# A change to a kernel

A Trainium2 kernel in Tile for eight cores. Each change is traced through the code before it is run; then its result is given, and at the end why.

## The inputs

From the reference program:

~~~python
D_MODEL = 1024
BATCH = 1
SEQ = 256
DEPTH = 2
CHUNK = 64
Q_BLOCK = 128
A_HEADS = 8
A_HEAD_DIM = 64
IDX_HEADS = 4
IDX_DIM = 64
TOPK_MAX = 256
B_HEADS = 4
B_HEAD_DIM = 64
C_HEADS = 8
C_HEAD_DIM = 64
REL_BUCKETS = 32
REL_MAX_DIST = 128
D_FF = 2816
N_EXPERTS = 8
TOP_K_EXPERTS = 2
D_FF_EXPERT = 3584
EPS = 1e-6
SUBLN_EPS = 1e-5
A_WIDTH = A_HEADS * A_HEAD_DIM
B_WIDTH = B_HEADS * 2 * B_HEAD_DIM
C_WIDTH = C_HEADS * C_HEAD_DIM
BRANCH_WIDTHS = (A_WIDTH, B_WIDTH, C_WIDTH)
MIX_WIDTH = A_WIDTH + B_WIDTH + C_WIDTH
N_BRANCHES = 3
IN_SIZES = (A_WIDTH, A_WIDTH, A_WIDTH,
            IDX_HEADS * IDX_DIM, IDX_DIM, IDX_HEADS,
            B_WIDTH, B_WIDTH, B_WIDTH,
            C_WIDTH, C_WIDTH, C_WIDTH,
            N_BRANCHES * D_MODEL)
IN_WIDTH = sum(IN_SIZES)
N_DENSE = (DEPTH + 1) // 2
N_MOE = DEPTH // 2
kernel_name = "hybrid_dsa_diff_stickbreak_moe_block"
_drawn_inputs = setup_float32
def setup_float32(seed: int = 0) -> dict:
    key = jax.random.key(0)
    ks = jax.random.split(key, 24)
    nrm = jax.random.normal
    f32 = jnp.float32
    w_br = jnp.concatenate(
        [nrm(ks[7 + j], (DEPTH, w, D_MODEL), f32) * w ** -0.5 for j, w in enumerate(BRANCH_WIDTHS)],
        axis=1)
    return {
        "x": nrm(ks[0], (BATCH, SEQ, D_MODEL), f32),
        "c": nrm(ks[1], (BATCH, D_MODEL), f32),
        "w_ada": nrm(ks[2], (DEPTH, D_MODEL, 6 * D_MODEL), f32) * 0.5 * D_MODEL ** -0.5,
        "b_ada": nrm(ks[3], (DEPTH, 6 * D_MODEL), f32) * 0.02,
        "norm1_g": 1.0 + 0.02 * nrm(ks[4], (DEPTH, D_MODEL), f32),
        "norm2_g": 1.0 + 0.02 * nrm(ks[5], (DEPTH, D_MODEL), f32),
        "w_in": nrm(ks[6], (DEPTH, D_MODEL, IN_WIDTH), f32) * D_MODEL ** -0.5,
        "w_br": w_br,
        "w_out": nrm(ks[10], (DEPTH, D_MODEL, D_MODEL), f32) * D_MODEL ** -0.5,
        "rel_bias": nrm(ks[11], (REL_BUCKETS, A_HEADS + B_HEADS), f32) * 0.5,
        "lam_params": nrm(ks[12], (DEPTH, 4, B_HEAD_DIM), f32) * 0.1,
        "subln_g": 1.0 + 0.02 * nrm(ks[13], (DEPTH, 2 * B_HEAD_DIM), f32),
        "ffn_w1": nrm(ks[14], (N_DENSE, D_MODEL, D_FF), f32) * D_MODEL ** -0.5,
        "ffn_w3": nrm(ks[15], (N_DENSE, D_MODEL, D_FF), f32) * D_MODEL ** -0.5,
        "ffn_w2": nrm(ks[16], (N_DENSE, D_FF, D_MODEL), f32) * D_FF ** -0.5,
        "router_w": nrm(ks[17], (N_MOE, D_MODEL, N_EXPERTS), f32) * D_MODEL ** -0.5,
        "router_b": nrm(ks[18], (N_MOE, N_EXPERTS), f32) * 0.01,
        "moe_w1": nrm(ks[19], (N_MOE, N_EXPERTS, D_MODEL, D_FF_EXPERT), f32) * D_MODEL ** -0.5,
        "moe_w3": nrm(ks[20], (N_MOE, N_EXPERTS, D_MODEL, D_FF_EXPERT), f32) * D_MODEL ** -0.5,
        "moe_w2": nrm(ks[21], (N_MOE, N_EXPERTS, D_FF_EXPERT, D_MODEL), f32) * D_FF_EXPERT ** -0.5,
        "final_g": 1.0 + 0.02 * nrm(ks[22], (D_MODEL,), f32),
    }
def setup_float32(seed=0):
    import zlib
    import numpy as np
    out = dict(_drawn_inputs(seed))
    spreads = {}
    factors = {'norm1_g': 4.492,
     'norm2_g': 2.927,
     'lam_params': 3.734,
     'subln_g': 7.828,
     'router_b': 23.502,
     'final_g': 7.994}
    for name, (base, spread) in spreads.items():
        noise = np.random.default_rng([zlib.crc32(name.encode()), seed]).standard_normal(out[name].shape)
        drawn = base * np.exp(spread * noise) if base else spread * noise
        out[name] = __import__('jax').numpy.asarray(drawn.astype(out[name].dtype))
    for name, factor in factors.items():
        out[name] = (out[name] * factor).astype(out[name].dtype)
    return out
def setup_inputs():
    return {k: jnp.asarray(v).astype(jnp.bfloat16) for k, v in setup_float32(0).items()}
~~~

## The kernel

This version passes the check below. Parts that the changes do not touch are left out, as marked.

~~~python
import math
import numpy as np
import ml_dtypes
import concourse.bass as bass
from concourse import mybir
from concourse.kernels.custom_comms.mesh import (
    tile_mesh_allgather_device,
    tile_mesh_alltoall_device,
)
DBG = None
ALL = [list(range(8))]
AX = ("core_a", "core_b", "hbm")
BF = mybir.dt.bfloat16
F16 = mybir.dt.float16
F32 = mybir.dt.float32
ACT = mybir.ActivationFunctionType
OP = mybir.AluOpType
X = mybir.AxisListType.X
NEG = -1.0e30
# ... lines 20 to 27 left out
QI, KI, WI, KA = (0, 0), (0, 256), (0, 320), (0, 324)
QCB, KCB, V0 = (2, 0), (2, 128), (2, 256)
# ... lines 30 to 41 left out
def _consts():
# ... lines 43 to 48 left out
    ident = np.eye(128, dtype=np.float32)
    anti = ident[::-1].copy()
# ... lines 51 to 53 left out
    key = np.arange(256)
    cm0 = np.where(i[:, None] < key[None, :], 0.0, NEG)
    cm1 = np.where(i[:, None] < i[None, :], 0.0, NEG)
# ... lines 57 to 62 left out
    tri = np.where(i[:, None] >= i[None, :], -1.0, 0.0)
# ... lines 64 to 68 left out
    lim = np.zeros((8, 258), np.float32)
# ... lines 70 to 74 left out
def kernel(tc, ins, outs):
    nc = tc.nc
    out = outs[0]
    V, S, T, G = nc.vector, nc.scalar, nc.tensor, nc.gpsimd
    cst = {k: nc.inline_tensor(v, name="cst_" + k) for k, v in _consts().items()}
    pid = nc.sync.partition_id()
    head = pid // 2
    vpid = nc.vector.partition_id()
    spid = nc.scalar.partition_id()
    shalf = spid % 2
# ... lines 85 to 91 left out
    with contextlib.ExitStack() as es:
        one = es.enter_context(tc.sbuf_pool(name="one", bufs=1))
        mw = es.enter_context(tc.sbuf_pool(name="mw", bufs=14))
        wk = es.enter_context(tc.sbuf_pool(name="wk", bufs=1))
        ps = es.enter_context(tc.psum_pool(name="ps", bufs=3))
        pt = es.enter_context(tc.psum_pool(name="pt", bufs=5))
        dr = es.enter_context(tc.tile_pool(name="dr", bufs=1, space=bass.MemoryType.DRAM))
        def psum(name):
            return ps.tile([128, 512], F32, tag="ps", name=name)
        def psa(name):
            return pt.tile([128, 512], F32, tag="pt", name=name)
        blob = one.tile([128, 2824], BF, name="blob")
        pack, bmask, cf = blob[:, 0:768], blob[:, 768:1280], blob[:, 1280:2824].bitcast(F32)
        vec = one.tile([54, 128], BF, name="vec")
        crow = one.tile([8, 128], BF, name="crow")
        xrow = one.tile([32, 1024], BF, name="xrow")
        lim = one.tile([128, 258], F32, name="lim")
        onehot = one.tile([32, 512], BF, name="onehot")
        relb = one.tile([32, 12], BF, name="relb")
        nc.scalar.dma_start(out=crow[:], in_=ins["c"][0].rearrange("(k m) -> k m", m=128))
        nc.sync.dma_start(out=blob[:, 0:128], in_=cst["blob"][:, 0:128])
        warm = one.tile([128, 1], F32, name="warm")
        G.memset(warm[:], 0.0)
        S.activation(warm[:], warm[:], ACT.Silu)
        G.dma_start(out=vec[0:12], in_=ins["b_ada"].rearrange("l (f m) -> (l f) m", m=128))
        G.dma_start(out=vec[12:28], in_=ins["norm1_g"].rearrange("l (k m) -> (l k) m", m=128))
        G.dma_start(out=vec[28:44], in_=ins["norm2_g"].rearrange("l (k m) -> (l k) m", m=128))
# ... lines 119 to 128 stand in the diff
        def slot(name, a, b):
            return mw.tile([128, a, b], BF, tag="mw", name=name)
        bulk = []
        SYNC = mybir.DependencyInfo(mybir.DependencyClass.Sync, mybir.DependencyReason.DATA)
        def load(dst, src):
            d = nc.sync.dma_start(out=dst, in_=src)
            if len(bulk) >= AHEAD:
                tc.add_manual_dep(d.ins, bulk[-AHEAD].ins.name, SYNC, reason="bulk loads leave the rings to the exchanges")
            bulk.append(d)
        def load_k(dst, src, parts=1):
            n = 8 // parts
            for q in range(parts):
                load(dst[:, q * n:q * n + n, :], src[:, q * n:q * n + n, :])
        def load_ada(l):
            src = ins["w_ada"][l].rearrange("(k p) n -> p k n", p=128)
# ... lines 144 to 146 left out
        def load_in(l):
            src = ins["w_in"][l].rearrange("(k p) n -> p k n", p=128)
            w = win[l] = [slot(f"win{l}_{i}", 8, 512) for i in range(3)] + [slot(f"win{l}_3", 8, 384)]
            for ti, dst, off, n, idx in ((0, 0, 1536, 324, None), (0, 324, 512, 128, head), (1, 0, 0, 512, None),
                                         (2, 256, 1024, 64, pid), (2, 320, 4420, 64, pid), (2, 384, 2884, 128, head),
                                         (2, 0, 3396, 64, pid), (2, 64, 1860, 64, pid), (2, 128, 3908, 64, pid), (2, 192, 2372, 64, pid),
                                         (3, 0, 4932, 384, pid)):
                s = src[:, :, off:off + n] if idx is None else src[:, :, bass.ds(idx * n + off, n)]
                load_k(w[ti][:, :, dst:dst + n], s, 4 if n > 128 else n // 64)
        def load_br(l):
            t = [slot(f"wb{l}_{j}", 4, 1024) for j in range(3)]
            o = [slot(f"wo{l}_{j}", 4, 1024) for j in range(2)]
            wx[l] = (t, o)
            for dst, src in zip((t[2], t[1], t[0], o[0], o[1]), (ins["w_br"][l, 1024:], ins["w_br"][l, 512:1024], ins["w_br"][l, 0:512],
                                                                 ins["w_out"][l, 0:512], ins["w_out"][l, 512:])):
# ... lines 162 to 168 stand in the diff
        fw2 = slot("fw2", 3, 1024)
        load_k(fw1, ins["ffn_w1"][0].rearrange("(k p) n -> p k n", p=128), 4)
        load_k(fw3, ins["ffn_w3"][0].rearrange("(k p) n -> p k n", p=128), 4)
        for b in range(2):
            load(fw2[:, b, :], ins["ffn_w2"][0, 128 * b:128 * b + 128])
# ... lines 174 to 184 stand in the diff
        def load_moe(n, i):
            if n == "moe_w2":
                t = slot(f"{n}_{i}", 4, 1024)
                for q in range(4):
                    load(t[:, q, :], moe_src[n][(4 * i + q) * 128:(4 * i + q + 1) * 128, :])
                return t
            t = slot(f"{n}_{i}", 8, 512)
            src = moe_src[n][:, i * 512:(i + 1) * 512].rearrange("(k p) n -> p k n", p=128)
            for q in range(4):
                load(t[:, 2 * q:2 * q + 2, :], src[:, 2 * q:2 * q + 2, :])
            return t
        moe1 = [(load_moe("moe_w1", i), load_moe("moe_w3", i)) for i in range(7)]
# ... lines 197 to 204 stand in the diff
        G.memset(eps5[:], 1e-5)
        cps = ps.tile([128, 8], BF, tag="ps", name="cpsum")
        T.transpose(cps[:], crow[:], ident[0:8, 0:8])
        sc_c = one.tile([128, 8, 2], BF, name="sc_c")
        csil = one.tile([128, 8], F32, name="csil")
        S.activation(csil[:], cps[:], ACT.Silu)
        logexp()
        V.tensor_copy(sc_c[:, :, 0], csil[:])
        V.tensor_tensor(sc_c[:, :, 1], csil[:], sc_c[:, :, 0], OP.subtract)
        vps = ps.tile([128, 54], BF, tag="ps", name="vps")
        T.transpose(vps[:], vec[:], ident[0:54, 0:54])
        vt = one.tile([128, 54], F32, name="vt")
# ... lines 217 to 220 left out
        sub = [vt[:, 52:53], vt[:, 53:54]]
        def ada_mm(l):
            p = psum("ada")
            mine = one.tile([128, 6], F32, name=f"mine{l}")
            for f in range(6):
                for k in range(8):
                    T.matmul(p[:, 2 * f:2 * f + 2], lhsT=ada[l][f // 4][:, k, f % 4 * 128:f % 4 * 128 + 128], rhs=sc_c[:, k, :], start=k == 0, stop=k == 7)
            pv = p[:, 0:12].rearrange("p (j t) -> p j t", t=2)
            V.tensor_tensor(mine[:], pv[:, :, 0], vt[:, 6 * l:6 * l + 6], OP.add)
            V.tensor_tensor(mine[:], pv[:, :, 1], mine[:], OP.add)
            g = modt[l]
            for j in range(6):
                mod[6 * l + j] = g[:].rearrange("p r f -> p (r f)")[:, 8 * j:8 * j + 8]
            return mine
        modt = [one.tile([128, 8, 6], F32, name=f"mod{l}") for l in range(2)]
        mod = {}
        xt = one.tile([128, 8, 32], F32, name="xt")
        xps = ps.tile([128, 8, 32], BF, tag="ps", name="xps")
        for k in range(8):
            T.transpose(xps[:, k, :], xrow[:, k * 128:(k + 1) * 128], ident[0:32, 0:32])
        V.tensor_copy(xt[:], xps[:])
        fps = psum("fps")
        T.matmul(fps[0:12, :], lhsT=relb[:], rhs=onehot[:], start=True, stop=True)
        fsb = one.tile([12, 512], BF, name="fsb")
        V.tensor_copy(fsb[:], fps[0:12, :])
        fdr = dr.tile([12, 512], BF, name="fdr")
        nc.scalar.dma_start(out=fdr[:], in_=fsb[:])
        biasA = one.tile([128, 2, 256], BF, name="biasA")
        biasB = one.tile([128, 2, 256], BF, name="biasB")
        def skew(dst, row, start, n):
            src = fdr[bass.ds(row, 1), bass.ds(start, 256)]
            nc.scalar.dma_start(out=dst, in_=bass.AP(src.tensor, src.offset, [[1, n], [1, 256]]))
        for hh in range(8):
# ... lines 254 to 273 stand in the diff
            return ap8.unsqueeze(2).to_broadcast([128, 8, 32])
        def rms():
            sq = wk.tile([128, 8, 32], F32, tag="y0", name="sq")
            V.tensor_tensor(sq[:], xt[:], xt[:], OP.mult)
            sqs = wk.tile([128, 32], F32, name="sqs")
            V.tensor_reduce(sqs[:], sq[:].rearrange("p k t -> p t k"), axis=X, op=OP.add)
            sp = psum("sp")
            T.matmul(sp[:, 0:32], lhsT=mones, rhs=sqs[:], start=True, stop=True)
            r = wk.tile([128, 32], F32, name="rstd")
            S.activation(r[:], sp[:, 0:32], ACT.Ln, scale=-1.0 / 1024, bias=eps6[:])
            S.activation(r[:], r[:], ACT.Exp, scale=-0.5)
            return r[:].unsqueeze(1).to_broadcast([128, 8, 32])
        @contextlib.contextmanager
        def exchange(*tiles):
            with tc.collective(replica_groups=ALL, shared_outs=[t[:] for t in tiles], sems=len(tiles)) as cc:
                sems = iter(cc.sems)
                def send(tile_, src, pattern=None, dst=None):
                    sem = next(sems)
                    kw = {"repeat": pattern} if pattern else {"rearrange": "R P S F -> S P R F"}
                    inc = cc.remote_dma_broadcast_einops(tile_[:] if dst is None else dst, src, remote_sem=sem, **kw)
                    cc.wait_inc(sem, inc, acquire=[tile_[:]])
                yield send
        def pair(parts, x):
            V.tensor_copy(parts[0], x)
            if len(parts) == 2:
                V.tensor_tensor(parts[1], x, parts[0], OP.subtract)
        def norm_mod(gain, scl, shf, npr=2):
# ... lines 301 to 311 left out
            hg = [wk.tile([128, 8, 256], F16, name=f"hg{i}") for i in range(npr)]
# ... lines 313 to 318 left out
        def acc(out_, lhs, rhs, seq):
            for i, x in enumerate(seq):
                T.matmul(out_, lhsT=lhs(*x), rhs=rhs(*x), start=i == 0, stop=i == len(seq) - 1)
        def mixer(l):
            w = win[l]
            h, hb, hg = norm_mod(n1g[l], mod[6 * l + 1], mod[6 * l])
            dump(f"h{l}", h[:])
            KP = [(pr, k) for pr in range(2) for k in range(8)]
            NO = 2 if l == 0 else 1
            def proj(p, c, n, seq=KP):
                acc(p, lambda pr, k: w[c[0]][:, k, c[1]:c[1] + n], lambda pr, k: hg[pr][:, k, :], seq)
            p = psum("qi")
            for i in range(4):
                acc(p[0:64, i * 32:(i + 1) * 32], lambda pr, k: w[0][:, k, 64 * i:64 * i + 64], lambda pr, k: hb[pr][:, k, :], KP)
            acc(p[0:32, 128:132], lambda pr, k: hb[pr][:, k, :], lambda pr, k: w[0][:, k, 320:324], KP)
# ... lines 334 to 340 left out
            V.tensor_tensor(wi4[:], p[:, 132:136], h1hot, OP.mult)
            V.tensor_reduce(wi[:], wi4[:], axis=X, op=OP.add)
            p = psum("qa")
            for j in range(4):
                acc(p[:, j * 32:(j + 1) * 32], lambda pr, k: w[1][:, k, 128 * j:128 * j + 128], lambda pr, k: hb[pr][:, k, :], KP)
            for j in range(2):
                for i in range(2):
                    S.activation(qbd[64 * i:64 * i + 64, j:j + 3:2, (2 * j + i) * 32:(2 * j + i) * 32 + 32],
                                 p[64 * i:64 * i + 64, 0:128].rearrange("p (j t) -> p j t", t=32)[:, j:j + 3:2, :], ACT.Copy, scale=0.125)
            kag = wk.tile([128, 8, 128], F32, tag="x0", name="kag")
            vag = wk.tile([128, 2, 8, 64], F32, tag="x1", name="vag")
            crv = wk.tile([128, 8, 32], F32, name="crv")
# ... lines 353 to 376 stand in the diff
                V.tensor_tensor(sc[:], p[:, 0:256], lim[:, 0:256], OP.add)
                m8 = wk.tile([128, 8], F32, name="m8")
                for _ in range(8):
                    V.max(m8[:], sc[:])
# ... lines 381 to 401 stand in the diff
                T.matmul(z[:, 256:384], lhsT=kcb[0:64, 128:256], rhs=qcb[0:64, 128:256], start=True, stop=False)
                T.matmul(z[:, 256:384], lhsT=ident, rhs=cm1, start=False, stop=True)
                sp = wk.tile([128, 384], F32, tag="x7", name="sp")
# ... lines 405 to 425 stand in the diff
                for j in range(2):
                    proj(pg[:, 256 * j:256 * j + 256], (3, 128 * j), 128, GP)
                sa = psa("sa")
                for g in range(2):
                    for j in range(2):
# ... lines 431 to 449 stand in the diff
                e = wk.tile([128, 2, 256], F32, tag="x5", name="eA")
# ... lines 451 to 458 stand in the diff
                for i, (a, c, n) in enumerate(BLK):
                    V.tensor_scalar(eB[:, c:c + n], eB[:, c:c + n], smB[:, i:i + 1], None, OP.mult)
                V.reciprocal(sm[:], sm[:])
                for g in range(2):
                    V.tensor_scalar(e[:, g, :], e[:, g, :], sm[:, g:g + 1], None, OP.mult)
                pg2 = psum("g2")
                proj(pg2[:, 0:256], (3, 256), 128, GP)
                S.activation(gt[:, :, 2, :], pg2[:, 0:256].rearrange("p (s t) -> p s t", t=32), ACT.Exp, scale=-1.0)
                tpB = psa("tpB")
                T.transpose(tpB[:, 128:256], eB[:, 0:128], identf)
                T.transpose(tpB[:, 256:384], eB[:, 128:256], identf)
                T.transpose(tpB[:, 0:128], eB[:, 256:384], identf)
                pTb = wk.tile([128, 384], F32, name="pTb")
                V.tensor_copy(pTb[:], tpB[:, 0:384])
                tpA = psa("tpA")
                pTa = wk.tile([128, 2, 2, 128], F32, name="pTa")
                for g in range(2):
                    for b in range(2):
                        T.transpose(tpA[:, (2 * g + b) * 128:(2 * g + b + 1) * 128], e[:, g, b * 128:(b + 1) * 128], identf)
                V.tensor_copy(pTa[:].rearrange("p g b t -> p (g b t)"), tpA[:, :])
                gtf = gt[:].rearrange("p s f t -> p (s f t)")
                oc = psa("oc")
                T.matmul(oc[:, 0:256], lhsT=vc[:, 0].rearrange("p i d -> p (i d)"), rhs=wc[:, 0:256], start=True, stop=False)
                T.matmul(oc[:, 128:256], lhsT=vc[:, 1].rearrange("p i d -> p (i d)"), rhs=wc[:, 256:384], start=False, stop=True)
                cs = wk.tile([128, 8, 32], F32, tag="y2", name="cs")
                S.copy(cs[:].rearrange("p r t -> p (r t)"), oc[:, 0:256])
                send(crv, cs[:])
                S.activation(gtf, gtf, ACT.Ln, bias=1.0)
                ob = psa("ob")
                T.matmul(ob[:, 0:256], lhsT=vb[:, 0, :], rhs=pTb[:, 0:256], start=True, stop=False)
                T.matmul(ob[:, 128:256], lhsT=vb[:, 1, :], rhs=pTb[:, 256:384], start=False, stop=True)
                bs = wk.tile([128, 8, 32], F32, name="bs")
                V.tensor_copy(bs[:].rearrange("p r t -> p (r t)"), ob[:, 0:256])
# ... lines 492 to 500 stand in the diff
                        T.matmul(oa[:, j * 64:j * 64 + 64], lhsT=vag[:, b, 2 * j:2 * j + 2, :].rearrange("p r d -> p (r d)"),
                                 rhs=pTa[:, j // 2, b, 64 * (j % 2):64 * (j % 2) + 64], start=b == 0, stop=b == 1)
                oah = [wk.tile([128, 4, 32], F16, name=f"oa{i}") for i in range(NO)]
                for i in range(2):
# ... lines 505 to 526 stand in the diff
                    V.tensor_tensor(f[:], t_[0][:], t_[NO - 1][:], OP.add)
# ... lines 528 to 540 stand in the diff
                V.tensor_tensor(mm[:, 0], mm[:, 0], mm[:, 1], OP.add)
                V.tensor_tensor(mp[:, :, 1, :], mm[:, 0], mp[:, :, 0, :], OP.subtract)
            dump(f"merged{l}", mm[:, 0])
            p = psum("wo")
            nf = 32 * NO
            for n in range(8):
                acc(p[:, n * nf:n * nf + nf], lambda k: wx[l][1][k // 4][:, k % 4, n * 128:n * 128 + 128], lambda k: mp[:, k].rearrange("p r t -> p (r t)"), [(k,) for k in range(8)])
            d = wk.tile([128, 8, 32], F32, tag="y1", name="dx")
            p4 = p[:, 0:8 * nf].rearrange("p (k r t) -> p k r t", r=NO, t=32)
            if NO == 2:
                V.tensor_tensor(d[:], p4[:, :, 1, :], bc(mod[6 * l + 2]), OP.mult)
                V.tensor_tensor(xt[:], xt[:], d[:], OP.add)
            d = wk.tile([128, 8, 32], F32, tag="y2", name="dx")
            V.tensor_tensor(d[:], p4[:, :, 0, :], bc(mod[6 * l + 2]), OP.mult)
            V.tensor_tensor(xt[:], xt[:], d[:], OP.add)
            dump(f"xa{l}", xt[:])
        mine = ada_mm(0)
        with exchange(modt[0]) as send:
            send(modt[0], mine[:], "R p f -> S p R f")
        mixer(0)
        h, hb, hg = norm_mod(n2g[0], mod[4], mod[3])
        dump("h20", h[:])
        af = [wk.tile([128, 3, 256], F16, tag=f"x{7 + i}", name=f"af{i}") for i in range(2)]
        for b, n in enumerate((128, 128, 96)):
            p1, p3 = psum("f1"), psum("f3")
            for p, w in ((p1, fw1), (p3, fw3)):
                for pr in range(2):
                    for k in range(8):
                        T.matmul(p[0:n, 0:256], lhsT=w[:, k, b * 128:b * 128 + n], rhs=hg[pr][:, k, :], start=pr + k == 0, stop=pr * k == 7)
            s1 = wk.tile([128, 256], F32, tag="y2", name="s1")
            S.activation(s1[0:n], p1[0:n, 0:256], ACT.Silu)
            V.tensor_tensor(s1[0:n], p3[0:n, 0:256], s1[0:n], OP.mult)
# ... lines 573 to 579 stand in the diff
                    p = psum("fo")
                    k = 4 * q + kk
                    for pr in range(2):
                        for b, n in enumerate((128, 128, 96)):
                            T.matmul(p[:, 0:256], lhsT=fw2[0:n, b, k * 128:(k + 1) * 128], rhs=af[pr][0:n, b, :], start=pr + b == 0, stop=pr * b == 2)
                    (S.copy if k % 2 else V.tensor_copy)(pf[:, :, kk, :], p[:, 0:256].rearrange("p (s t) -> p s t", t=32))
                send(rf[q], pf[:].rearrange("p s k t -> p s (k t)"))
                rv = rf[q]
                d = wk.tile([128, 4, 32], F32, name=f"df{q}")
                V.tensor_reduce(d[:].rearrange("p k t -> p (k t)"), rv[:].rearrange("p r f -> p f r"), axis=X, op=OP.add)
                V.tensor_tensor(d[:], d[:], mod[5][:, 4 * q:4 * q + 4].unsqueeze(2).to_broadcast([128, 4, 32]), OP.mult)
                V.tensor_tensor(xt[:, 4 * q:4 * q + 4, :], xt[:, 4 * q:4 * q + 4, :], d[:], OP.add)
        dump("xm0", xt[:])
        mixer(1)
        wrf = one.tile([128, 8, 8], F32, name="wrf")
        V.tensor_copy(wrf[:], wr[:])
        identh = one.tile([128, 128], F16, name="identh")
        V.tensor_copy(identh[:], ident)
        h, hb, _ = norm_mod(n2g[1], mod[10], mod[9], 0)
        dump("h21", h[:])
        hm = [wk.tile([128, 4, 2, 128], F16, tag=f"hg{i}", name=f"hm{i}") for i in range(2)]
        wall = wk.tile([128, 2, 8], F32, name="wall")
        with exchange(*hm, wall) as send:
# ... lines 603 to 651 left out
        hx = wk.tile([128, 8, CAP], F16, tag="wc", name="hx")
# ... lines 653 to 685 left out
        def scatter(y, wts, halfw, n0, n1, pw):
            for n in range(n0, n1):
                p = psa("sct")
                for q, (yy, ww) in enumerate(zip(y, wts)):
                    T.matmul(p[:, 0:256], lhsT=yy[:, (n - n0) * 128:(n - n0) * 128 + 128], rhs=ww, start=q == 0, stop=q == len(y) - 1)
                dst = pw[:, :, n - n0, :].rearrange("p r (a q) -> p r a q", a=2)
                (S.copy if n % 2 else V.tensor_copy)(dst, p[:, 0:256].rearrange("p (a r q) -> p r a q", a=2, r=8))
        def add_in(rv, n0, n1):
            p = psum("rp")
            c = 32 * (n1 - n0)
            for r in range(8):
                T.matmul(p[:, 0:c], lhsT=ident, rhs=rv[:, r, :], start=r == 0, stop=r == 7)
            d = wk.tile([128, n1 - n0, 32], F32, tag="y1", name="dx")
            V.tensor_tensor(d[:], p[:, 0:c].rearrange("p (k t) -> p k t", t=32), mod[11][:, n0:n1].unsqueeze(2).to_broadcast([128, n1 - n0, 32]), OP.mult)
            V.tensor_tensor(xt[:, n0:n1], xt[:, n0:n1], d[:], OP.add)
        rvm = [wk.tile([128, 8, 128], BF, tag=f"x{i + 2}", name=f"rvm{i}") for i in range(2)]
        with exchange(*rvm) as send:
            for hh in range(2):
                yp = psa("y")
                for f in range(28):
                    T.matmul(yp[0:CAP, :], lhsT=am[:, f, :], rhs=moe2[f // 4][:, f % 4, 512 * hh:512 * hh + 512], start=f == 0, stop=f == 27)
                yb = wk.tile([CAP, 512], BF, tag=("kcb", "qcb")[hh], name=f"yb{hh}")
                S.copy(yb[:], yp[0:CAP, :])
# ... lines 709 to 715 stand in the diff
        with tc.If(over > CAP):
            G2 = wk.tile([128, 2, REST], F16, tag="G1", name="G2")
            p = ps.tile([128, 512], F16, tag="ps", name="gwp2")
            GwT2 = wk.tile([RH, 2, 256], F16, tag="x5", name="GwT2")
            for a in range(2):
                V.tensor_scalar(G2[:, a, :], iota1[:, CAP:256], slot1[:, a:a + 1], w2t[:, a:a + 1], OP.is_equal, OP.mult)
                for q in range(2):
                    T.transpose(p[0:RH, q * 256 + a * 128:q * 256 + a * 128 + 128], G2[:, a, q * RH:(q + 1) * RH], identh[:])
            V.tensor_copy(GwT2[:].rearrange("p q t -> p (q t)"), p[0:RH, :])
            for a in range(2):
                V.tensor_scalar(G2[:, a, :], iota1[:, CAP:256], slot1[:, a:a + 1], None, OP.is_equal)
            hx2 = wk.tile([128, 8, REST], F16, tag="x2", name="hx2")
            for k in range(8):
                p = psum("hx2")
# ... lines 730 to 732 left out
            y2p = [psa(f"y2_{i}") for i in range(4)]
            for f in range(28):
                wa = slot(f"wa{f}", 3, 1024)
                for i, nm in enumerate(("moe_w1", "moe_w3")):
                    nc.sync.dma_start(out=wa[:, i, :].rearrange("p (k n) -> p k n", k=8), in_=moe_src[nm][:, f * 128:(f + 1) * 128].rearrange("(k p) n -> p k n", p=128))
                nc.sync.dma_start(out=wa[:, 2, :], in_=moe_src["moe_w2"][f * 128:(f + 1) * 128, :])
                p1, p3 = psum("m1b"), psum("m3b")
                for i, p in enumerate((p1, p3)):
                    for k in range(8):
                        T.matmul(p[:, 0:REST], lhsT=wa[:, i, k * 128:(k + 1) * 128], rhs=hx2[:, k, :], start=k == 0, stop=k == 7)
                s1 = wk.tile([128, REST], F32, tag="x7", name="s1b")
                S.activation(s1[:], p1[:, 0:REST], ACT.Silu)
                am2 = wk.tile([128, REST], BF, tag="x8", name="am2")
                V.tensor_tensor(am2[:], p3[:, 0:REST], s1[:], OP.mult)
                for q in range(2):
                    for hh in range(2):
                        T.matmul(y2p[2 * q + hh][0:RH, :], lhsT=am2[:, q * RH:(q + 1) * RH], rhs=wa[:, 2, 512 * hh:512 * hh + 512], start=f == 0, stop=f == 27)
            y2 = wk.tile([RH, 2, 1024], BF, tag="x0", name="y2")
# ... lines 751 to 762 stand in the diff
        V.tensor_tensor(y[:], xt[:], bc(fg), OP.mult)
        yb = wk.tile([128, 8, 32], BF, name="hb")
        V.tensor_tensor(yb[:], y[:], r, OP.mult)
        yg = [slot(f"yg{i}", 8, 512) for i in range(2)]
        with exchange(*yg) as send:
            for i in range(2):
                p = ps.tile([32, 512], BF, tag="ps", name=f"yps{i}")
                for k in range(4):
                    T.transpose(p[:, k * 128:(k + 1) * 128], yb[:, 4 * i + k, :], ident)
                yr = wk.tile([32, 512], BF, tag=f"x{5 + i}", name=f"yr{i}")
                (S.copy if i else V.tensor_copy)(yr[:], p[:])
                send(yg[i], yr[:], "R p f -> S p R f", yg[i][0:32])
                (nc.scalar if i else nc.sync).dma_start(out=out[0].rearrange("(r p) d -> p r d", p=32)[:, :, 512 * i:512 * i + 512], in_=yg[i][0:32])
~~~

## The check

Each version is built for the chip and then run in the instruction-level simulator with its race detector on. The run must end, and the outputs must be finite and agree with the reference within bounds. A version can fail by a data race, a semaphore race, a deadlock, NaN or inf, wrong values, a read of memory that it has not written, or a refusal by the build. The simulator fills memory that was never written with NaN and refuses most reads of bytes that still belong to an earlier tile. Tile gives a tile its slot at its first write; tiles of one tag take their slots in the order in which the code first writes them, while other ready work may be reordered; a deadlock over slots is found when the kernel is built. The race detector takes semaphore waits and drains, with what follows from them, as order. Queue order serves between TensorE's matmuls and transposes, except in the row-tile case below; on another engine it does not order a compute instruction's write after an earlier compute instruction's read, whatever the distance. It also counts as data races, when nothing orders them, two engines on one PSUM bank and 32-partition quadrant, reads included; two matmuls from different row tiles of one tiling mode into one bank and quadrant; and two Pool instructions in which different Q7 cores both read or both write the same 16 partitions, the cores being counted from each operand's start partition. A wait on an engine's compute instruction covers its earlier compute instructions. Most reads of SBUF or PSUM bytes last written under another tensor's name are refused, padding included.

## Change 1, to the kernel above

~~~diff
--- before.py
+++ after.py
@@ -119,10 +119,9 @@
         G.dma_start(out=vec[44:52], in_=ins["final_g"].rearrange("(k m) -> k m", m=128))
         G.dma_start(out=vec[52:54], in_=ins["subln_g"][:, :])
         nc.scalar.dma_start(out=xrow[:], in_=ins["x"][0])
-        nc.scalar.dma_start(out=blob[:, 128:2824], in_=cst["blob"][:, 128:2824])
         nc.scalar.dma_start(out=relb[:], in_=ins["rel_bias"][:, :])
         nc.scalar.dma_start(out=onehot[:], in_=cst["onehot"][:, :])
-        nc.scalar.dma_start(out=lim[:], in_=cst["lim"][bass.ds(spid, 1), :].to_broadcast([128, 258]))
+        nc.sync.dma_start(out=lim[:], in_=cst["lim"][bass.ds(pid, 1), :].to_broadcast([128, 258]))
         def logexp():
             tc.keep_in_program_order(S.preload_act_table_set("natural_log_exp_and_others"))
         ada, win, wx = [None, None], [None, None], [None, None]
@@ -162,7 +161,9 @@
                 for q in range(4):
                     load(dst[:, q, :], src[128 * q:128 * q + 128, :])
         load_ada(0)
+        load(blob[:, 768:2824], cst["blob"][:, 768:2824])
         load_in(0)
+        load(blob[:, 128:768], cst["blob"][:, 128:768])
         load_br(0)
         fw1 = slot("fw1", 8, 352)
         fw3 = slot("fw3", 8, 352)
@@ -174,11 +175,11 @@
         load(fw2[0:96, 2, :], ins["ffn_w2"][0, 256:352])
         load_ada(1)
         wr = one.tile([128, 8, 8], BF, name="wr")
-        nc.sync.dma_start(out=wr[:], in_=ins["router_w"][0].rearrange("(k p) e -> p k e", p=128))
+        load(wr[:], ins["router_w"][0].rearrange("(k p) e -> p k e", p=128))
         br = one.tile([32, 8], BF, name="br")
-        nc.sync.dma_start(out=br[:], in_=ins["router_b"][:, :].to_broadcast([32, 8]))
+        load(br[:], ins["router_b"][:, :].to_broadcast([32, 8]))
         lamp = one.tile([128, 2, 256], BF, name="lamp")
-        nc.sync.dma_start(out=lamp[:], in_=ins["lam_params"].rearrange("l a d -> (l a d)").unsqueeze(0).to_broadcast([128, 512]))
+        load(lamp[:], ins["lam_params"].rearrange("l a d -> (l a d)").unsqueeze(0).to_broadcast([128, 512]))
         load_in(1)
         load_br(1)
         moe_src = {n: ins[n][0, 0] for n in ("moe_w1", "moe_w3", "moe_w2")}
@@ -197,8 +198,11 @@
         moe2 = [load_moe("moe_w2", i) for i in range(7)]
         ident, anti, anti32 = pack[:, 0:128], pack[:, 128:256], pack[:, 256:384]
         cm0, cm1 = pack[:, 384:640], pack[:, 640:768]
-        identf, tri, mones = cf[:, 0:128], cf[:, 128:256], cf[:, 256:384]
+        identf, tri = cf[:, 0:128], cf[:, 128:256]
         rep, h1hot, iota1 = cf[:, 384:512], cf[:, 512:516], cf[:, 516:772]
+        monest = one.tile([128, 128], F32, name="mones")
+        G.memset(monest[:], -1.0)
+        mones = monest[:]
         eps6 = one.tile([128, 1], F32, name="eps6")
         G.memset(eps6[:], 1e-6)
         eps5 = one.tile([128, 1], F32, name="eps5")
@@ -254,20 +258,7 @@
             skew(biasA[hh % 4 * 32:hh % 4 * 32 + 32, hh // 4, :], hh, (spid * -32) + 225, 32)
         for a in range(2):
             skew(biasB[:, a, :], spid // 2 + 8, 129 - 128 * a, 128)
-        V.tensor_tensor(biasB[:].rearrange("p a k -> p (a k)"), biasB[:].rearrange("p a k -> p (a k)"), bmask, OP.add)
         nlam = []
-        for l in range(2):
-            pr = wk.tile([128, 2, 64], F32, name="lpr")
-            V.tensor_tensor(pr[:], lamp[:, l, :].rearrange("p (a b d) -> p a b d", a=2, b=2)[:, :, 0, :],
-                            lamp[:, l, :].rearrange("p (a b d) -> p a b d", a=2, b=2)[:, :, 1, :], OP.mult)
-            sm = wk.tile([128, 2], F32, name="lsm")
-            V.tensor_reduce(sm[:], pr[:], axis=X, op=OP.add)
-            S.activation(sm[:], sm[:], ACT.Exp)
-            t = one.tile([128, 1], F32, name=f"nlam{l}")
-            V.tensor_tensor(t[:], sm[:, 1:2], sm[:, 0:1], OP.subtract)
-            V.tensor_scalar(t[:], t[:], -(0.8 - 0.6 * math.exp(-0.3 * l)), None, OP.add)
-            V.tensor_scalar(t[:], t[:], lim[:, 257:258], lim[:, 256:257], OP.mult, OP.add)
-            nlam.append(t)
         qbd = one.tile([128, 4, 128], F32, name="qbd")
         G.memset(qbd[:], 0.0)
         def bc(ap8):
@@ -353,24 +344,20 @@
             brv = wk.tile([128, 8, 32], F32, name="brv")
             grv = wk.tile([128, 8, 3, 32], F32, tag="x3", name="grv")
             gates = grv[:].rearrange("p r f t -> p (r f) t")
-            with exchange(kag, vag, grv, crv, brv, *([modt[1]] if l == 0 else [])) as send:
+            with exchange(kag, vag, grv, crv, brv) as send:
                 pk = psum("ki")
                 proj(pk[0:64, 0:256], KI, 64)
                 ki = wk.tile([64, 256], F32, name="ki")
                 V.tensor_copy(ki[:], pk[0:64, 0:256])
-                pa = psum("ka")
-                proj(pa[:, 0:256], KA, 128)
-                kas = wk.tile([128, 128], F32, name="kas")
-                S.copy(kas[:], pa[:, bass.ds(shalf * 128, 128)])
-                send(kag, kas[:], "R p f -> S p R f")
                 pd = psum("dots")
                 T.matmul(pd[:, 0:256], lhsT=qi[:], rhs=ki[:], start=True, stop=True)
                 rw = wk.tile([128, 256], F32, tag="y0", name="rw")
                 V.tensor_scalar(rw[:], pd[:, 0:256], 0.0, wi[:], OP.max, OP.mult)
-                pv = psum("v")
-                def proj_v(a):
-                    acc(pv[:, a * 256:(a + 1) * 256], lambda pr, k: hg[pr][:, k, a * 128:(a + 1) * 128], lambda pr, k: w[2][:, k, 256:512], KP)
-                proj_v(0)
+                kcb = wk.tile([128, 256], F32, name="kcb")
+                qcb = wk.tile([128, 256], F32, name="qcb")
+                p = psum("kcb")
+                proj(p[:, 0:256], KCB, 128)
+                S.copy(kcb[:], p[:, 0:256])
                 p = psum("score")
                 T.matmul(p[:, 0:256], lhsT=rep, rhs=rw[:], start=True, stop=True)
                 sc = wk.tile([128, 256], F32, tag="y1", name="sc")
@@ -381,21 +368,9 @@
                     V.match_replace(sc[:], m8[:], sc[:], TAKEN)
                 mk = wk.tile([128, 256], BF, name="mk")
                 V.tensor_scalar(mk[:], sc[:], TAKEN, NEG, OP.not_equal, OP.mult)
-                proj_v(1)
-                pv3 = pv[:, :].rearrange("p (a n) -> p a n", a=2)
-                vas = wk.tile([128, 2, 64], F32, name="vas")
-                S.copy(vas[:], pv3[:, :, 0:64])
-                send(vag, vas[:], "R p b d -> S p b R d")
-                kcb = wk.tile([128, 256], F32, name="kcb")
-                qcb = wk.tile([128, 256], F32, name="qcb")
-                p = psum("kcb")
-                proj(p[:, 0:256], KCB, 128)
-                S.copy(kcb[:], p[:, 0:256])
                 p = psum("qcb")
                 proj(p[:, 0:256], QCB, 128)
                 S.activation(qcb[:], p[:, 0:256], ACT.Copy, scale=0.125)
-                vc = wk.tile([128, 2, 2, 64], F32, name="vc")
-                vb = wk.tile([128, 2, 128], F32, name="vb")
                 z = psa("z")
                 T.matmul(z[:, 0:256], lhsT=kcb[0:64, 0:128], rhs=qcb[0:64, 0:256], start=True, stop=False)
                 T.matmul(z[:, 0:256], lhsT=ident, rhs=cm0, start=False, stop=True)
@@ -405,21 +380,53 @@
                 spl = wk.tile([128, 384], F32, tag="x8", name="spl")
                 S.activation(sp[:], z[:, 0:384], ACT.Abs)
                 S.activation(spl[:], z[:, 0:384], ACT.Relu)
+                zs = wk.tile([128, 384], F32, name="zs")
+                S.copy(zs[:], z[:, 0:384])
                 S.activation(sp[:], sp[:], ACT.Exp, scale=-1.0)
                 S.activation(sp[:], sp[:], ACT.Ln, bias=1.0)
-                for i in range(2):
-                    S.copy(vc[:, :, i, :], pv3[:, :, 64:128])
-                S.copy(vb[:], pv3[:, :, 128:256])
                 sb = psa("sb")
                 BLK = ((1, 0, 256), (0, 256, 128))
                 for a, c, n in BLK:
                     T.matmul(sb[:, c:c + n], lhsT=qcb[64:128, a * 128:(a + 1) * 128], rhs=kcb[64:128, 0:n], start=True, stop=False)
+                    T.matmul(sb[:, c:c + n], lhsT=anti, rhs=bmask[:, a * 256:a * 256 + n], start=False, stop=False)
                     T.matmul(sb[:, c:c + n], lhsT=anti, rhs=biasB[:, a, 0:n], start=False, stop=True)
                 nmB = wk.tile([128, 2], F32, name="nmB")
                 smB = wk.tile([128, 2], F32, name="smB")
                 eB = wk.tile([128, 384], F32, name="eB")
                 for i, (a, c, n) in enumerate(BLK):
                     V.tensor_reduce(nmB[:, i:i + 1], sb[:, c:c + n], axis=X, op=OP.max, negate=True)
+                pa = psum("ka")
+                proj(pa[:, 0:256], KA, 128)
+                kas = wk.tile([128, 128], F32, name="kas")
+                S.copy(kas[:], pa[:, bass.ds(shalf * 128, 128)])
+                send(kag, kas[:], "R p f -> S p R f")
+                pv = psum("v")
+                def proj_v(a):
+                    acc(pv[:, a * 256:(a + 1) * 256], lambda pr, k: hg[pr][:, k, a * 128:(a + 1) * 128], lambda pr, k: w[2][:, k, 256:512], KP)
+                proj_v(0)
+                proj_v(1)
+                pv3 = pv[:, :].rearrange("p (a n) -> p a n", a=2)
+                vas = wk.tile([128, 2, 64], F32, name="vas")
+                S.copy(vas[:], pv3[:, :, 0:64])
+                send(vag, vas[:], "R p b d -> S p b R d")
+                vc = wk.tile([128, 2, 2, 64], F32, name="vc")
+                vb = wk.tile([128, 2, 128], F32, name="vb")
+                for i in range(2):
+                    S.copy(vc[:, :, i, :], pv3[:, :, 64:128])
+                S.copy(vb[:], pv3[:, :, 128:256])
+                if l == 0:
+                    for i in range(2):
+                        pr = wk.tile([128, 2, 64], F32, name="lpr")
+                        V.tensor_tensor(pr[:], lamp[:, i, :].rearrange("p (a b d) -> p a b d", a=2, b=2)[:, :, 0, :],
+                                        lamp[:, i, :].rearrange("p (a b d) -> p a b d", a=2, b=2)[:, :, 1, :], OP.mult)
+                        sm = wk.tile([128, 2], F32, name="lsm")
+                        V.tensor_reduce(sm[:], pr[:], axis=X, op=OP.add)
+                        S.activation(sm[:], sm[:], ACT.Exp)
+                        t = one.tile([128, 1], F32, name=f"nlam{i}")
+                        V.tensor_tensor(t[:], sm[:, 1:2], sm[:, 0:1], OP.subtract)
+                        V.tensor_scalar(t[:], t[:], -(0.8 - 0.6 * math.exp(-0.3 * i)), None, OP.add)
+                        V.tensor_scalar(t[:], t[:], lim[:, 257:258], lim[:, 256:257], OP.mult, OP.add)
+                        nlam.append(t)
                 GP = KP[0:8 * NO]
                 gt = wk.tile([128, 8, 3, 32], F32, tag="x2", name="gt")
                 pg = psum("g01")
@@ -431,19 +438,18 @@
                         T.matmul(sa[:, g * 256:(g + 1) * 256], lhsT=qbd[:, 2 * g + j, :], rhs=kag[:, 4 * g + 2 * j:4 * g + 2 * j + 2, :].rearrange("p r t -> p (r t)"),
                                  start=g + j == 0, stop=False, skip_group_check=True)
                     T.matmul(sa[:, g * 256:(g + 1) * 256], lhsT=anti32, rhs=biasA[:, g, :], start=False, stop=False, skip_group_check=True)
-                R, R2 = psa("R"), psa("R2")
-                T.matmul(R[:, 0:256], lhsT=kcb[0:64, 0:128], rhs=qcb[0:64, 0:256], start=True, stop=False)
-                T.matmul(R[:, 0:256], lhsT=ident, rhs=cm0, start=False, stop=False)
-                T.matmul(R2[:, 0:128], lhsT=kcb[0:64, 128:256], rhs=qcb[0:64, 128:256], start=True, stop=False)
-                T.matmul(R2[:, 0:128], lhsT=ident, rhs=cm1, start=False, stop=False)
                 for g in range(2):
                     T.matmul(sa[:, g * 256:(g + 1) * 256], lhsT=ident, rhs=mk[:], start=False, stop=True, skip_group_check=True)
                 nm = wk.tile([128, 2], F32, name="nmA")
                 V.tensor_reduce(nm[:], sa[:, :].rearrange("p (g k) -> p g k", g=2), axis=X, op=OP.max, negate=True)
-                for i, s in enumerate((spl, sp)):
-                    T.matmul(R2[:, 0:128], lhsT=tri, rhs=s[:, 256:384], start=False, stop=i == 1)
-                    T.matmul(R[:, 128:256], lhsT=mones, rhs=s[:, 256:384], start=False, stop=False)
-                    T.matmul(R[:, 0:256], lhsT=tri, rhs=s[:, 0:256], start=False, stop=i == 1)
+                R = psa("R")
+                for c, n, terms in ((256, 128, ((tri, 256, 0, 128),)), (0, 256, ((mones, 256, 128, 128), (tri, 0, 0, 256)))):
+                    seq = [(lh, s, c0, o, m) for s in (spl, sp) for lh, c0, o, m in terms]
+                    seq = sorted(seq, key=lambda x: x[4] != n)
+                    seq = seq[:1] + seq[2:] + seq[1:2]
+                    for i, (lh, s, c0, o, m) in enumerate(seq):
+                        T.matmul(R[:, c + o:c + o + m], lhsT=lh, rhs=s[:, c0:c0 + m], start=i == 0, stop=i == len(seq) - 1)
+                V.tensor_tensor(zs[:], R[:, 0:384], zs[:], OP.add)
                 wc = wk.tile([128, 384], F32, name="wc")
                 for i, (a, c, n) in enumerate(BLK):
                     S.activation(eB[:, c:c + n], sb[:, c:c + n], ACT.Exp, bias=nmB[:, i:i + 1], accum_out=smB[:, i:i + 1])
@@ -451,8 +457,7 @@
                 sm = wk.tile([128, 2], F32, name="smA")
                 for g in range(2):
                     S.activation(e[:, g, :], sa[:, g * 256:(g + 1) * 256], ACT.Exp, bias=nm[:, g:g + 1], accum_out=sm[:, g:g + 1])
-                S.activation(wc[:, 256:384], R2[:, 0:128], ACT.Exp)
-                S.activation(wc[:, 0:256], R[:, 0:256], ACT.Exp)
+                S.activation(wc[:], zs[:], ACT.Exp)
                 S.activation(gt[:, :, 0:2, :].rearrange("p s f t -> p f s t"), pg[:, 0:512].rearrange("p (f s t) -> p f s t", f=2, t=32), ACT.Exp, scale=-1.0)
                 V.reciprocal(smB[:], smB[:])
                 V.tensor_scalar(smB[:], smB[:], nlam[l][:], None, OP.mult)
@@ -492,9 +497,22 @@
                 send(brv, bs[:])
                 S.activation(gtf, gtf, ACT.Exp, scale=-1.0)
                 send(grv, gt[:].rearrange("p r j t -> p r (j t)"), dst=grv[:].rearrange("p r j t -> p r (j t)"))
-                if l == 0:
-                    mine = ada_mm(1)
-                    send(modt[1], mine[:], "R p f -> S p R f")
+                och = [wk.tile([128, 4, 32], F16, name=f"oc{i}") for i in range(NO)]
+                for i in range(2):
+                    s = slice(64 * i, 64 * i + 64)
+                    pair([o[s] for o in och], crv[s, i::2, :])
+                obr = wk.tile([128, 4, 32], F32, name="obr")
+                V.tensor_tensor(obr[:], brv[:, 0::2, :], brv[:, 1::2, :], OP.add)
+                osq = wk.tile([128, 4, 32], F32, name="osq")
+                V.tensor_tensor(osq[:], obr[:], obr[:], OP.mult)
+                p = psa("oss")
+                T.matmul(p[:, 0:128], lhsT=mones, rhs=osq[:].rearrange("p h t -> p (h t)"), start=True, stop=True)
+                S.activation(osq[:].rearrange("p h t -> p (h t)"), p[:, 0:128], ACT.Ln, scale=-1.0 / 128, bias=eps5[:])
+                S.activation(osq[:], osq[:], ACT.Exp, scale=-0.5)
+                V.tensor_tensor(obr[:], obr[:], osq[:], OP.mult)
+                V.tensor_scalar(obr[:], obr[:], sub[l], 1.0 - (0.8 - 0.6 * math.exp(-0.3 * l)), OP.mult, OP.mult)
+                obh = [wk.tile([128, 4, 32], F16, name=f"ob{i}") for i in range(NO)]
+                pair([o[:] for o in obh], obr[:])
                 oa = psa("oa")
                 for j in range(4):
                     for b in range(2):
@@ -505,22 +523,6 @@
                     s = slice(64 * i, 64 * i + 64)
                     src = oa[s, 0:256].rearrange("p (j i t) -> p j i t", i=2, t=32)[:, :, i, :]
                     pair([o[s] for o in oah], src)
-            och = [wk.tile([128, 4, 32], F16, name=f"oc{i}") for i in range(NO)]
-            for i in range(2):
-                s = slice(64 * i, 64 * i + 64)
-                pair([o[s] for o in och], crv[s, i::2, :])
-            obr = wk.tile([128, 4, 32], F32, name="obr")
-            V.tensor_tensor(obr[:], brv[:, 0::2, :], brv[:, 1::2, :], OP.add)
-            osq = wk.tile([128, 4, 32], F32, name="osq")
-            V.tensor_tensor(osq[:], obr[:], obr[:], OP.mult)
-            p = psa("oss")
-            T.matmul(p[:, 0:128], lhsT=mones, rhs=osq[:].rearrange("p h t -> p (h t)"), start=True, stop=True)
-            S.activation(osq[:].rearrange("p h t -> p (h t)"), p[:, 0:128], ACT.Ln, scale=-1.0 / 128, bias=eps5[:])
-            S.activation(osq[:], osq[:], ACT.Exp, scale=-0.5)
-            V.tensor_tensor(obr[:], obr[:], osq[:], OP.mult)
-            V.tensor_scalar(obr[:], obr[:], sub[l], 1.0 - (0.8 - 0.6 * math.exp(-0.3 * l)), OP.mult, OP.mult)
-            obh = [wk.tile([128, 4, 32], F16, name=f"ob{i}") for i in range(NO)]
-            pair([o[:] for o in obh], obr[:])
             if DBG is not None:
                 for nm_, t_ in (("oa", oah), ("ob", obh), ("oc", och)):
                     f = wk.tile([128, 4, 32], F32, name="dbgo")
@@ -528,13 +530,13 @@
                     dump(f"{nm_}{l}", f[:])
             mm = wk.tile([128, 3, 8, 32], F32, tag="x6", name="mm")
             CP = [(pr, c) for pr in range(NO) for c in range(4)]
-            for j, o in ((2, och), (0, oah), (1, obh)):
+            for j, o in ((2, och), (1, obh), (0, oah)):
                 p = psum(f"br{j}")
                 for n in range(8):
                     acc(p[:, n * 32:n * 32 + 32], lambda pr, c: wx[l][0][j][:, c, n * 128:n * 128 + 128], lambda pr, c: o[pr][:, c, :], CP)
                 V.tensor_tensor(mm[:, j], p[:, 0:256].rearrange("p (n t) -> p n t", t=32), gates[:, 8 * j:8 * j + 8, :], OP.mult)
-                if j == 0:
-                    V.tensor_tensor(mm[:, 0], mm[:, 0], mm[:, 2], OP.add)
+                if j == 1:
+                    V.tensor_tensor(mm[:, 1], mm[:, 1], mm[:, 2], OP.add)
             mp = wk.tile([128, 8, NO, 32], F16, name="mp")
             V.tensor_tensor(mp[:, :, 0, :], mm[:, 0], mm[:, 1], OP.add)
             if NO == 2:
@@ -573,7 +575,9 @@
             pair([x[0:n, b, :] for x in af], s1[0:n])
         logexp()
         rf = [wk.tile([128, 8, 128], F32, tag=f"x{q + 2}", name=f"rf{q}") for q in range(2)]
-        with exchange(*rf) as send:
+        with exchange(modt[1], *rf) as send:
+            mine = ada_mm(1)
+            send(modt[1], mine[:], "R p f -> S p R f")
             for q in range(2):
                 pf = wk.tile([128, 8, 4, 32], F32, tag=f"x{q}", name=f"pf{q}")
                 for kk in range(4):
@@ -709,7 +713,8 @@
                 pw = wk.tile([128, 8, 4, 32], BF, tag=("x5", "pTa")[hh], name=f"pwm{hh}")
                 scatter([yb], [GwT[:]], None, 4 * hh, 4 * hh + 4, pw)
                 send(rvm[hh], pw[:].rearrange("p s k t -> p s (k t)"))
-                add_in(rvm[hh], 4 * hh, 4 * hh + 4)
+                if hh == 0:
+                    add_in(rvm[0], 0, 4)
         REST = 256 - CAP
         RH = REST // 2
         over = nc.values_load(mosti[0:1, 0:1], min_val=0, max_val=256)
@@ -751,12 +756,13 @@
             for q in range(2):
                 for hh in range(2):
                     V.tensor_copy(y2[:, q, 512 * hh:512 * hh + 512], y2p[2 * q + hh][0:RH, :])
-            pw2 = wk.tile([128, 8, 8, 32], BF, tag="x3", name="pw2")
+            pw2 = wk.tile([128, 8, 8, 32], BF, tag="hg1", name="pw2")
             scatter([y2[:, q, :] for q in range(2)], [GwT2[:, q, :] for q in range(2)], None, 0, 8, pw2)
             rv2 = wk.tile([128, 8, 256], BF, tag="hg0", name="rv2")
             tile_mesh_alltoall_device(tc, rv2[:], pw2[:].rearrange("p s k t -> p s (k t)"), replica_groups=ALL)
             add_in(rv2, 0, 8)
             logexp()
+        add_in(rvm[1], 4, 8)
         dump("xm1", xt[:])
         r = rms()
         y = wk.tile([128, 8, 32], F32, name="hown")
~~~

### Trace

1. Hunks in order.
 - Setup DMAs: the single scalar-queue load of `blob[:, 128:2824]` goes. `lim` is now fetched on sync with `pid`.
 - `load(blob[:, 768:2824])` and `load(blob[:, 128:768])` join the bulk chain around `load_in(0)`.
 - `wr`, `br`, `lamp` also become `load`s.
 - `mones` becomes a new [128,128] F32 tile, set to -1.0 on Pool.
 - The add of `bmask` into `biasB` and the `nlam` loop leave the setup.
 - Mixer: `modt[1]` leaves the exchange; the `ka` and `v` projections move after `sb`. `zs` is new, `bmask` enters `sb` by matmul, and `nlam` is built when `l == 0`.
 - `R2` is removed; `R` holds 384 columns in one bank.
 - The `och`/`obr` work moves into the exchange before `oa`. Branch merge order becomes 2, 1, 0.
 - FFN: `exchange(modt[1], *rf)` with `ada_mm(1)` inside.
 - MoE: `add_in(rvm[1], 4, 8)` moves after the `If`; `pw2` goes from tag `x3` to `hg1`.

2. Does every blob column have a writer before its first read? 0:128 is written by the kept sync DMA; 768:2824 and 128:768 by the two loads. Together these give 0:2824. All loads stand before `ident, anti, anti32 = pack[...]` in the program, so Tile makes each read wait. `lim` row `pid` is the same row as `spid`, and the sync-side register serves a sync-side DMA. `spid` is still used by `skew` on scalar.

3. Can the new bulk loads deadlock? `load` adds a dependency on `bulk[-AHEAD]`, which is always an earlier DMA on sync. The dependency points backward, so it makes no cycle on its own. The slots must be counted next.
 - `mw` has 14 slots. With two tiles for `ada` (index `f // 4` reaches 0 and 1): ada0 2, win0 4, br0 5 (`t` 3, `o` 2), fw 3, sum 14.
 - Tiles 15 and 16 (ada1) need two freed slots; `ada_mm(0)` frees ada0.
 - `lamp` comes after ada1 on sync and is needed only in mixer 0, after `ada_mm(0)`.
 - win1 (4) and br1 (5) need nine slots; win0 and br0 are freed by mixer 0, which waits for none of the later loads.
 - The first MoE tiles take slots from fw and ada1. ada1 is now freed in the FFN rather than in mixer 0. Nothing that FFN or `ada_mm(1)` reads lies behind those MoE loads, so the wait ends.
 - Lines 144 to 146, which allocate `ada`, are not printed.

4. Is `mones` -1.0 the old value? `rms` uses `scale=-1.0 / 1024` and `oss` `scale=-1.0 / 128`, both on its products, so a negative one is what the uses need. It is written by Pool before any reader, in SBUF, which Pool may write. Its start partition is 0, so each core writes its own partitions.

5. `nlam`: `nlam[l][:]` is read at `V.tensor_scalar(smB...)`, after the `l == 0` block has appended both entries; mixer 1 finds entry 1. `lpr` and `lsm` are reused for i=1 after i=0's readers, through Tile. The rebinding of `sm` ends at `smA`. Every `pr` in the projections is a lambda argument, so the tile named `pr` does not leak in.

6. Mask by matmul. `bmask[:, a * 256:a * 256 + n]`: for a=1, columns 256:512; for a=0, columns 0:128. These match `biasB[:, a, 0:n]` in the flattened layout the removed add used. `anti` only reverses rows, as it does for the bias, so the sum is bias plus mask. `NEG` is finite, so a zero product stays zero. The group for a=1 is finished before a=0's start clears the bank's bits. Both K=64 matmuls use partitions 64:128, one row tile; the others use K=128.

7. `R` by hand, as one bank holds two groups.
 - c=256, n=128: seq is tri·spl, tri·sp. Sorting and `seq[:1] + seq[2:] + seq[1:2]` leave two entries in place; start on the first, stop on the second.
 - c=0, n=256: raw order mones·spl, tri·spl, mones·sp, tri·sp. The stable sort puts m=256 first: tri·spl, tri·sp, mones·spl, mones·sp. The rotation gives tri·spl, mones·spl, mones·sp, tri·sp.
 - The start matmul covers 0:256; the mones products then add to 128:256; the stop covers 0:256.
 Does the second start destroy columns 256:384? The Trainium skill's PSUM page says that `first_mm` clears bits over the bank, not data; the first group has no further matmul. Its data stays.

8. `zs` is copied from `z[:, 0:384]`, masks included, and `V.tensor_tensor(zs, R, zs, add)` has one PSUM input. The old `R` rebuilt the same scores and masks by matmul, so the exponent is equal. Masked entries are near -1e30 and `Exp` gives 0. `zs` is fully written first; it costs 1,536 bytes and `monest` 512, a small growth.

9. PSUM slots. `ps` has 3: ki, dots, kcb, score, qcb, ka, v, g01, g2. `pv` is released by the `vas`, `vc`, `vb` copies, and only it and `pg` are held for long. `pt` has 5: z, sb, sa, R, tpB fill it; tpA takes z's slot after `zs` and the other z readers. No holder waits for a later tile.

10. Exchange semaphores: kag, vag, grv, crv, brv make five; sends are kag, vag, crv, brv, grv, also five. In the FFN modt[1], rf0, rf1 make three of three. `crv` and `brv` are now read inside the scope: each `send` issues `cc.wait_inc(sem, inc, acquire=[tile_[:]])`, as for `kag`, which is read inside too. Can TensorE at `oss` wait on `brv` while a peer waits for this core? All five sends precede `oss` in program order and need nothing from it, so no cycle forms.

11. `mod[6..11]` come from `ada_mm(1)` in the FFN. Mixer 0 uses `mod[0..2]`, the FFN 3 to 5, mixer 1 starts at 6. Written before read.

12. Merge: j=1 adds mm2 into mm1; then mp0 = mm0 + mm1; for NO=2, mm0 += mm1 and the residue is mm0 - mp0. The three branches are each counted once.

13. Is `rvm[1]` (tag `x3`) overwritten in the `If`? Tags there are G1, x5, x2, x7, x8, x0, hg1, hg0, y1, and `pw2` no longer uses x3. `hx2` on x2 replaces `rvm[0]`, already added at hh == 0. `hg1` holds `hm[1]`; `pw2` needs 8·8·32·2 = 4,096 bytes, the size of `hg` (8·256·2). `rv2` already takes `hg0` the same way. Lines 730 to 732 are not printed. The sum into `xt[4:8]` only changes order, and it stands before `rms()`.

14. Weighing. No step left a fault. The riskiest access is the late read of `rvm[1]` across the `If`, closed by `tag="hg1"` on `pw2`; next is the shared bank of `R`, closed by the completed first group. Hidden lines keep a small doubt on slots and space. The forecast is a pass.

Verdict before the run: it passes the check (chance of passing: 86 in 100).

### Result

The version passed the check.

## Why change 1 passed

A near version deadlocked:

~~~text
concourse.bass_interp.DeadlockException: Deadlock detected!
Tile pw2_3888 (needed by I-2993, BassTileConditionalBlock from kernel.py::721) is waiting for a slot of tag 'x3' of pool 'wk' (bufs=1); all of that tag's slots are held by rvm1_2872.
If the tiles on a line above must be live at the same time, raise bufs= for their tag or give some of them another tag.
Core 0, ins I-3942, InstMatmult from kernel.py::701 deadlocked waiting for instruction I-3929, InstMatmult from kernel.py::701 to start in instruction I-3942
Core 0, ins I-3943, InstMatmult from kernel.py::701 deadlocked waiting for instruction I-3929, InstMatmult from kernel.py::701 to start in instruction I-3943
[cut]
~~~

From that version to this one:

~~~diff
--- before.py
+++ after.py
@@ -757,5 +757,5 @@
                 for hh in range(2):
                     V.tensor_copy(y2[:, q, 512 * hh:512 * hh + 512], y2p[2 * q + hh][0:RH, :])
-            pw2 = wk.tile([128, 8, 8, 32], BF, tag="x3", name="pw2")
+            pw2 = wk.tile([128, 8, 8, 32], BF, tag="hg1", name="pw2")
             scatter([y2[:, q, :] for q in range(2)], [GwT2[:, q, :] for q in range(2)], None, 0, 8, pw2)
             rv2 = wk.tile([128, 8, 256], BF, tag="hg0", name="rv2")
~~~

The likeliest place to break was the life of `rvm[1]`, allocated with `tag=f"x{i + 2}"`, so on `x3`. The change leaves only `if hh == 0:` with `add_in(rvm[0], 0, 4)` before the conditional block and puts `add_in(rvm[1], 4, 8)` after `with tc.If(over > CAP):`. `rvm[1]` therefore stays live across the whole block, and nothing in the block may ask for `x3`.

The near version kept `pw2` on `tag="x3"`. Its message names the pair: `pw2` is waiting for a slot of tag 'x3', with `bufs=1`, held by `rvm1`, and the conditional block needs that slot. The block, scheduled as one unit, waited for a release that only the later `add_in` could give. The matmult lines after it do not name the pair.

The line that closes this is `pw2 = wk.tile([128, 8, 8, 32], BF, tag="hg1", name="pw2")`. In the kernel before the change `pw2` also sat on `x3`, but `add_in(rvm[hh], ...)` ran for both halves before the block, so `rvm[1]` was already released.

The rule, from the message: tiles live at the same time cannot share a one-slot tag. Tile found the deadlock while building, so that version gives no program and nothing reaches a chip.

The trace in hindsight. The forecast was right. Step 13 decided it: it placed `rvm[1]` on `x3`, listed the `wk` tags that the printed lines of the block use (it left out `mw`, `ps` and `pt`, which belong to other pools), and named `tag="hg1"` on `pw2`; step 14 ranked that access first. Its sizes recount: 8·8·32·2 = 8·256·2 = 4,096 bytes. Step 3's 2 + 4 + 5 + 3 = 14 holds, as does step 7's order. Steps 3 and 13 said that they lean on left-out lines. Step 4's sign of the old `mones` and step 6's finite `bmask` contents rest on constants that are not printed. The pass settles, for the simulator, the slot, space and value doubts, and those constants as far as the check reaches.

To carry over. When a tile's last read is moved past a `tc.If` block, list every tag that the block allocates and check that none is the one-slot tag which that tile still holds.
